# A change to a kernel

A Trainium2 kernel in raw Bass. Each change is traced through the code before it is run; then its result is given, and at the end why.

## The inputs

From the reference program:

~~~python
D_MODEL = 1024
BATCH = 1
SEQ = 512
DEPTH = 2
GRID_W = 64
CTX_LEN = 256
N_BRANCH = 4
BRANCH_W = D_MODEL // 2
GDN_HEADS = 4
GDN_DK = BRANCH_W // GDN_HEADS
GDN_DV = BRANCH_W // GDN_HEADS
GDN_CONV = 4
GDN_CHUNK = 64
HY_W = BRANCH_W
HY_ORDER = 2
HY_CONV = 3
HY_EMB = 33
HY_BANDS = (HY_EMB - 1) // 2
HY_FH = 64
HY_DECAY_TARGET = 1e-2
HY_FAST_PCT = 0.3
HY_SLOW_PCT = 1.5
HY_MIN_DECAY = math.log(HY_DECAY_TARGET) / HY_SLOW_PCT
HY_MAX_DECAY = math.log(HY_DECAY_TARGET) / HY_FAST_PCT
GQA_HEADS = 4
GQA_KV = 2
GQA_HD = BRANCH_W // GQA_HEADS
DIFF_HEADS = 4
DIFF_HD = BRANCH_W // DIFF_HEADS
DIFF_QK = DIFF_HD // 2
Q_BLOCK = 128
ROPE_THETA = 10000.0
EPS = 1e-6
ALPHA = (2.0 * DEPTH) ** 0.25
BETA = (8.0 * DEPTH) ** -0.25
N_IN = (3 * GDN_HEADS * GDN_DK + 4 * GDN_HEADS + BRANCH_W + 4 * HY_W + 2 * GQA_HEADS * GQA_HD + 2 * GQA_KV * GQA_HD
        + 4 * DIFF_HEADS * DIFF_QK + DIFF_HEADS * DIFF_HD + BRANCH_W + N_BRANCH * D_MODEL)
F32 = jnp.float32
~~~

The reference program's inputs, by name, type and shape:

~~~text
x: float32 [1, 512, 1024]
c: float32 [1, 1024]
ctx: float32 [1, 256, 1024]
c_ctx: float32 [1024]
w_ada: float32 [2, 1024, 3072]
b_ada: float32 [2, 3072]
w_in: float32 [2, 1024, 11792]
gdn_conv: float32 [2, 4, 1536]
gdn_a_log: float32 [2, 2, 4]
gdn_dt_bias: float32 [2, 2, 4]
gdn_norm: float32 [2, 128]
hy_conv: float32 [2, 3, 1536]
hy_w1: float32 [2, 33, 64]
hy_b1: float32 [2, 64]
hy_w2: float32 [2, 64, 64]
hy_b2: float32 [2, 64]
hy_w3: float32 [2, 64, 64]
hy_b3: float32 [2, 64]
hy_w4: float32 [2, 64, 2048]
hy_freq: float32 [2, 64]
hy_bias: float32 [2, 2, 512]
gqa_qn: float32 [2, 128]
gqa_kn: float32 [2, 128]
diff_lam: float32 [2, 4, 64]
diff_norm: float32 [2, 128]
w_br: float32 [2, 4, 512, 1024]
w_out: float32 [2, 1024, 1024]
ln_g: float32 [2, 1024]
ln_b: float32 [2, 1024]
~~~

## The kernel

This version passes the check below. Parts that the changes do not touch are left out, as marked.

~~~python
import math
from contextlib import ExitStack
import numpy as np
import concourse.bass as bass
from concourse import mybir
D = 1024
LAT, CTX = 512, 256
TOK = LAT + CTX
DEPTH = 2
BW = D // 2
HEADS, HD = 4, 128
KV = 2
# ... lines 13 to 16 left out
ALPHA = (2.0 * DEPTH) ** 0.25
P = 128
KT = D // P
LT, CT = LAT // P, CTX // P
NT = LT + CT
BT = BW // P
RAW, CONV = 3, 3
# ... lines 24 to 59 left out
def opening(l):
# ... lines 61 to 129 left out
    yield "nrm", 3, 0
    yield "turn", 0, 0
    for q in range(4):
        yield "ada", 1, q
        if q == 1:
            yield "sum", 5, 0
            yield "nrm", 4, 0
            yield "gain", 3, 0
    yield "nrm", 5, 0
    yield "gain", 4, 0
    yield "stat", 0, 0
    yield "turn", 1, 0
    for t in range(4):
        yield "tap", 0, t
        yield "ada", 2, t
        if t == 0:
            yield "gain", 5, 0
# ... lines 147 to 177 left out
            yield "put", 1, 0
            yield "blk", 1, 2
        if q == 2:
            yield "put", 1, 1
# ... lines 182 to 189 stand in the diff
                yield "out", 2 * h + n, q
# ... lines 191 to 220 stand in the diff
    s = []
    for kind, a, b in opening(l):
        if kind == "ada":
            s += [("ada", a, b)]
    for n, b in enumerate(BRANCHES):
        gates = [("w", O_MG + D * n + P * d) for d in range(8)]
# ... lines 227 to 249 left out
    return s
STREAM = [(l, *x) for l in range(DEPTH) for x in stream_of(l)]
IS_RAW = [x[1] == "ada" for x in STREAM]
CONV_AT = [i for i, r in enumerate(IS_RAW) if not r]
# ... lines 254 to 259 stand in the diff
LOW_AT = ((("product", 0), ("product", 1), ("apart", 2), ("together", 2)),
          (("product", 0), ("together", 0), ("apart", 1), ("product", 1), ("together", 1)))
IN_CHAIN = {HYENA_AT[l] + 7 + 8 * o + x: (l, o, *at) for l in range(DEPTH) for o in range(2)
            for x, at in enumerate(LOW_AT[l])}
CHAIN_LOW = {at: c for c, at in IN_CHAIN.items()}
LAYER_AT = [sum(x[0] < l for x in STREAM) for l in range(DEPTH)]
class Lane:
    def __init__(self, eng, sems):
        self.eng, self.sems = eng, sems
        self.made, self.due, self.pieces, self.owner = {}, {}, 0, {}
    def done(self, ins, name):
        ins.then_inc(self.sems[name], 1)
        self.made[name] = self.made.get(name, 0) + 1
    def own(self, name):
        self.eng.wait_ge(self.sems[name], self.made[name])
    def step(self, ins, name):
        self.done(ins, name)
        self.own(name)
    def take(self, name, n=1):
        self.due[name] = self.due.get(name, 0) + n
        self.eng.wait_ge(self.sems[name], self.due[name])
# ... lines 281 to 284 left out
    def piece(self):
        self.pieces += 1
        self.eng.wait_ge(self.sems["stream_used"], self.pieces)
    def skip(self, n):
        self.pieces += n
def trunk(nc, A, out):
    es = ExitStack()
    with es:
        def sb(name, shape, dt=f32, stack=es):
            return stack.enter_context(nc.sbuf_tensor("t_" + name, shape, dt))
        names = ("stream_used", "w_hi", "w_ready", "fence_pe", "fence_act", "fence_dve", "act_step", "dve_step",
                 "ada_silu", "ada_row", "ada_t", "ada_mod",
                 "f_mlp", "f_arg", "f_sin", "f_h4", "f_sd", "f_w4", "f_fo", "f_oc", "f_ev", "f_stage",
                 "ln_var", "ln_sd", "ln_n", "ln_x", "ln_t", "ln_u", "ln_split",
# ... lines 299 to 305 left out
                 "mg_sil", "mg_y", "mg_sg", "mg_br", "mg_acc", "gl_mm", "gl_ev",
# ... lines 307 to 310 left out
                 "wo_in", "wo_gb", "wo_gb_ok", "wo_t", "wo_h", "wo_x", "wo_g", "wo_out", "wo_end",
                 "ld_c", "ld_const", "ld_filter", "ld_par", "ld_h", "ld_part", "ld_ftab", "st_h")
        sems = {n: es.enter_context(nc.semaphore(n)) for n in names}
        bada_ld = [es.enter_context(nc.semaphore(f"bada_ld{i}")) for i in range(2)]
        raw_ld = [es.enter_context(nc.semaphore(f"raw_ld{i}")) for i in range(RAW)]
# ... lines 316 to 320 left out
        logits = nc.dram_tensor("gate_logits", (DEPTH, 4, KT + max(SCAN_SILU), P, TOK), f32, kind="Internal").ap()
        ps = es.enter_context(nc.psum_tensor("ps", [P, 8, 512], f32))
        ps_flat = ps[:, :, :].rearrange("p a b -> p (a b)")
        def inverse_at(st, j):
# ... lines 325 to 330 stand in the diff
            return ps[:, 2 * i:2 * i + 2, :].rearrange("p a b -> p (a b)")
        with ExitStack() as m:
            early = sb("early", [P, KT * TOK], stack=m)
# ... lines 334 to 339 stand in the diff
        acc_t = acc[:, :].rearrange("p (i d) -> p i d", i=NT)
        raw = sb("raw", [P, RAW, 1024])
        with ExitStack() as m:
            mask_f = sb("mask_f", [P, 2 * LEVELS * P], stack=m)
        whi, wlo = sb("whi", [P, CONV, 1024], f32r), sb("wlo", [P, CONV, 1024], f32r)
# ... lines 345 to 348 left out
        grow = sb("grow", [2, D])
        sel = sb("sel", [2, 2, P])
        cs = sb("cs", [P, KT, 2])
# ... lines 352 to 360 left out
        near = slice(0, 64), slice(64, P)
# ... lines 362 to 373 left out
        with ExitStack() as m:
# ... lines 375 to 379 left out
            craw = sb("craw", [P, KT, 2], stack=m)
# ... lines 381 to 390 left out
        with ExitStack() as m:
# ... lines 392 to 399 left out
            with ExitStack() as m2:
# ... lines 401 to 403 left out
                wab = sb("wab", [P, KT * 16], stack=m2)
                wab_hi, wab_lo = sb("wab_hi", [P, KT * 16], f32r, m2), sb("wab_lo", [P, KT * 16], f32r, m2)
# ... lines 406 to 444 left out
        with ExitStack() as m:
# ... lines 446 to 448 left out
            wmv = sb("wmv", [P, NT, 2], stack=m)
            wrs = sb("wrs", [P, NT], stack=m)
            sb("pad_wrs", [P, 416], stack=m)
            gb = sb("gb", [P, 2, D], stack=m)
            lng = sb("lng", [P, 2, D], stack=m)
# ... lines 454 to 456 left out
        htile = oT[:, :, :].rearrange("p a b -> p (a b)").rearrange("p (i d) -> p i d", i=3)
# ... lines 458 to 493 left out
        def out_bank(l, h, n, x):
            return 3 * n + x if l == 0 else 4 * h + 2 * n + x
        def mixed(k, w):
            if k < EARLY:
                return ma_hi[:, k, w], ma_lo[:, k, w]
            return mb_hi[:, k - EARLY, w], mb_lo[:, k - EARLY, w]
# ... lines 500 to 549 left out
        def _(sp):
            at, spectra = [0], [0]
            def load(dst, src, name):
                sp.dma_start(dst, src).then_inc(sems[name], 16)
            def pieces(n):
                for _ in range(n):
                    s = at[0]
                    if s >= RAW:
                        if IS_RAW[s - RAW]:
                            sp.wait_ge(sems["stream_used"], s - RAW + 1)
                        else:
                            sp.wait_ge(sems["w_ready"], CONV_OF[s - RAW] + 1)
                    sp.dma_start(raw[:, s % RAW, :], source(STREAM[s])).then_inc(raw_ld[s % RAW], 16)
                    at[0] += 1
            def class_table(dst, name):
                x = A["fwd"][0].rearrange("(q r) (c k f) -> q r c k f", r=CLASS, c=2, k=LT)
                for k in range(LT):
                    load(dst[32 * k:32 * k + 32, :, :, :], x[:, :, :, k, :], name)
            def parity_table(dst, name):
                x = A["fwd"][4][:, 0:2 * CTX].rearrange("p (c t f) -> p c t f", c=2, t=CT)
                y = dst.rearrange("p (r c f) -> p r c f", r=2, c=2)
# ... lines 571 to 583 left out
            def fenced(n):
                for w in ("pe", "act", "dve"):
                    sp.wait_ge(sems["fence_" + w], n)
            def spectrum(l, st, o, m):
                i = spectra[0]
                if i >= 2:
                    sp.wait_ge(sems["hy_h"], i - 1)
                for a in range(2):
                    if st:
                        sp.dma_start(hring[:, i % 2, :, a, :], A["hs"][l, st, o, a]).then_inc(hs_ld[i % 2], 16)
                    else:
                        x = A["hs"][l, st, o, :, :, a, m * 256:m * 256 + 256].rearrange("g p w -> p g w")
                        y = hring[:, i % 2, a, :, :].rearrange("p b w -> p (b w)").rearrange("p (g w) -> p g w", g=4)
                        sp.dma_start(y, x).then_inc(hs_ld[i % 2], 16)
                spectra[0] += 1
            def skip_tile(l, i):
                n = (NT if l else 0) + i
                if i >= 3:
                    sp.wait_ge(sems["wo_h"], n - 2)
                sp.dma_start(htile[:, n % 3, :], residual(l, i)).then_inc(ht_ld[n % 3], 16)
            def outputs(l):
# ... lines 605 to 613 stand in the diff
                for a, b in segs(l == 0):
                    u = stored[0]
                    sp.wait_ge(sems["gl_ev"], u + 1)
                    stage = (g_gst, h_gst, a_gst, a_gst)[n]
                    sp.dma_start(logits[l, n, j, :, a:b], stage[:, u % 2, 0:b - a]).then_inc(gl_st[u % 2], 16)
                    stored[0] += 1
            def stored_by(n):
                for i in range(2):
                    sp.wait_ge(gl_st[i], 16 * ((n + 1 - i) // 2))
            def silu_loads(l):
                sp.wait_ge(sems["on_x"], 2 * NT * l + 1)
                stored_by(stored[0] - LAST_TILES * len(segs(l == 0)))
                w = TOK if l == 0 else LAT
                for j in range(SCAN_SILU[l]):
                    sp.dma_start(sil_s[:, j, 0:w], logits[l, 0, KT + j, :, 0:w]).then_inc(sems["ld_c"], 16)
            def gate_loads(l, n):
# ... lines 630 to 632 left out
                for d in range(KT):
                    if d < WOVEN:
                        sp.dma_start(sg[:, d, 0:w], logits[l, n, d, :, 0:w]).then_inc(sg_ld[d // 4], 16)
                    pieces(1 if d >= x else 0)
                pieces(1)
# ... lines 638 to 643 left out
            def open_loads(l):
                for kind, a, b in opening(l):
                    if kind == "ada" and (a, b) in ((0, 3), (1, 0), (2, 0), (3, 0), (4, 0), (5, 0)):
                        if a >= 2:
                            sp.wait_ge(sems["ada_row"], 6 * l + a - 1)
                        elif a == 0 and l:
                            sp.wait_ge(sems["wo_t"], 2 * NT)
                        sp.dma_start(bada[:, a % 2, :], A["b_ada"][l][:, a * 512:(a + 1) * 512]).then_inc(bada_ld[a % 2], 16)
                    if kind == "ada" and (a, b) == (3, 1) and l == 0:
                        parity_table(fctab, "ld_c")
                    if kind == "ada" and (a, b) == ((2, 0) if l else (4, 1)):
                        if l:
                            sp.wait_ge(sems["wo_h"], NT)
                        class_table(ftab, "ld_ftab")
                    if kind == "ada":
                        pieces(1)
            for l in range(DEPTH):
# ... lines 661 to 664 left out
                pieces(3)
                fenced(f0 + 2)
                load(wab[:, :], A["w_ab"][l], "ld_part")
                pieces(12)
                for j in (*range(5), *range(KT, KT + SCAN_SILU[l]), 5, 6):
                    pieces(1)
# ... lines 671 to 675 left out
                for i in range(2):
                    sp.wait_ge(hs_st[i], 16 * HS_DONE[l])
                coming = [(st, o, m) for o in range(2) for kind, st, m in convolution(l, o) if kind == "fwd"]
                order, half, used, due = [], 0, 4, []
                for o in range(2):
                    for kind, st, m in convolution(l, o):
                        if kind == "next":
                            used += 1
                        if kind == "inv":
                            due.append((used, "spectrum"))
                        if kind == "gate":
                            for _ in range(m):
                                half += 1
                                if half % 2 == 0:
                                    used += 1
                                    due.append((used, "gate"))
                    used += 2
                tables, tile = transform_tables(l), 0
                for n in range(12 + WOVEN):
                    pieces(1)
# ... lines 696 to 700 left out
                    while due and due[0][0] <= n + 3 - RAW - CONV + 2:
# ... lines 702 to 716 left out
                pieces(8)
                for j in range(WOVEN):
                    pieces(1)
# ... lines 720 to 724 left out
                pieces(12)
                for j in range(WOVEN):
                    pieces(1)
# ... lines 728 to 731 left out
                pieces(2)
                if l + 1 < DEPTH:
                    layer_inputs(l + 1)
                    for dst, src in filter_inputs(l + 1):
                        load(dst, src, "ld_filter")
                load(lng[:, :, :], A["ln"][l], "ld_part")
                if l:
                    sp.wait_ge(sems["st_h"], 16 * NT)
# ... lines 740 to 751 stand in the diff
                if c in IN_CHAIN:
                    continue
# ... lines 754 to 761 stand in the diff
                        pool.wait_ge(sems["wo_g"], i + 1)
                        pool.tensor_tensor(acc_t[:, i, :], acc_t[:, i, :], lng[:, 1, :], ALU.add)\
                            .then_inc(sems["wo_out"], 1)
        @block.tensor
        def _(pe):
            ln = Lane(pe, sems)
            at, nslot, spectra, freed, owner = [0], [0], [0], {}, {}
            def claim(*banks):
                for b in banks:
                    if b in owner:
                        name, n = owner.pop(b)
                        pe.wait_ge(sems[name], n)
            def lend(name, *banks):
                freed[name] = freed.get(name, 0) + 1
                for b in banks:
                    owner[b] = (name, freed[name])
            def piece():
                s = at[0]
                at[0] += 1
                if IS_RAW[s]:
                    pe.wait_ge(raw_ld[s % RAW], RAW_DUE[s])
# ... lines 783 to 789 stand in the diff
                return pe.matmul(o, ll, rh, start=False, stop=last)
            def heads(bank, lhs, rhs):
                for h in range(HEADS):
                    c = slice(h * P, (h + 1) * P)
                    last = pe.matmul(ps[:, bank, c], lhs(h, c), rhs(h, c), start=True, stop=True)
                return last
            def small_blocks(bank, lhs, rhs, whole=False):
                for h in range(HEADS):
                    for k in range(4):
                        r, c = slice(32 * k, 32 * k + 32), slice(h * 64 + 32 * (k % 2), h * 64 + 32 * (k % 2) + 32)
                        a = slice(h * P + 32 * k, h * P + 32 * k + 32) if whole else c
                        last = pe.matmul(ps[r, bank, c], lhs[r, a], rhs[r, c], start=True, stop=True)
                return last
            def blocks(bank, lhs, rhs, apart=None, whole=False, lv=LEVELS):
                if lv <= IN_DVE:
                    return small_blocks(bank, lhs, rhs, whole)
                for h in range(HEADS):
                    c = slice(h * 64, h * 64 + 64)
                    for k in range(2) if apart is None else (apart,):
                        m = k if apart is None else 1 - k
                        a = slice(h * P + near[m].start, h * P + near[m].stop) if whole else c
                        last = pe.matmul(ps[near[m], bank, c], lhs[near[k], a], rhs[near[k], c], start=True, stop=True)
                return last
            def turn(bank, src):
                for h in range(HEADS):
                    last = pe.transpose(ps[:, bank, h * P:(h + 1) * P], src[:, h * P:(h + 1) * P], ident)
                return last
            def project(full, reader, first=False):
# ... lines 818 to 820 left out
                hi, lo = piece()
                for k in range(KT):
                    if first:
                        ln.take("ln_split")
                    for a, b in segs(full):
                        last = mm3(slot(i)[:, a:b], hi[:, k * P:(k + 1) * P], lo[:, k * P:(k + 1) * P],
                                   u_hi[:, k, a:b], u_lo[:, k, a:b], k == 0, k == KT - 1)
                ln.done(last, "stream_used")
                lend(reader, 2 * i, 2 * i + 1)
            def gate_steps(l, banks, n=WOVEN):
                x = 0
                for j in range(n):
                    hi, lo = piece()
                    for a, b in segs(l == 0):
                        bank = banks[x % len(banks)]
                        x += 1
                        claim(bank)
                        for k in range(KT):
                            last = mm3(ps[:, bank, 0:b - a], hi[:, k * P:(k + 1) * P], lo[:, k * P:(k + 1) * P],
                                       u_hi[:, k, a:b], u_lo[:, k, a:b], k == 0, k == KT - 1)
                            if k == KT - 1:
                                ln.done(last, "stream_used" if x % len(segs(l == 0)) == 0 else "gl_mm")
                                lend("gl_ev", bank)
# ... lines 844 to 852 left out
            def between(l, main, steps, phases, tiles_in):
                n = 0
                for p, _ in enumerate(main):
                    while n < halves_by(l, p + 1, phases, tiles_in):
                        for _ in range(KT // 2):
# ... lines 858 to 1160 left out
            def merge(l, n):
# ... lines 1162 to 1168 left out
                for p in range(4):
                    hi, lo = piece()
# ... lines 1171 to 1180 left out
            def hyena(l):
# ... lines 1182 to 1189 left out
                def forward(m):
                    for lo, name, reader in ((2, "f_fo", "hy_oc"), (0, "f_ev", "hy_ps")):
                        at = forward_at(0, m) + lo
# ... lines 1193 to 1274 left out
            def attend(l, diff):
# ... lines 1276 to 1307 left out
                def scores(n):
                    h, q = its[n]
                    ka, kb = keys(q)
                    for c in range(nh):
                        i = (n * nh + c) % 2
                        claim(2 * i, 2 * i + 1)
                        r = slice(64 * c, 64 * c + 64) if diff else slice(0, P)
# ... lines 1315 to 1345 left out
                def main():
# ... lines 1347 to 1357 left out
                        yield
                        if n:
                            weigh(n - 1)
                        yield
# ... lines 1362 to 1368 stand in the diff
                            for n in range(2):
                                claim(6 + n)
                                ln.done(pe.matmul(ps[:, 6 + n, :], sel[:, r, :], grow[:, n * 512:(n + 1) * 512],
                                                  start=True, stop=True), "wo_gb")
                                lend("wo_gb_ok", 6 + n)
                    if kind == "net":
                        network(l + 1, a, 3)
                    if kind == "out":
                        h, n = a // 2, a % 2
# ... lines 1378 to 1383 stand in the diff
                                claim(bank)
                            for kk in range(2):
                                k = 2 * b + kk
                                last = mm3(ps[:, bank, :], *mixed(k, slice(i * P, (i + 1) * P)),
# ... lines 1388 to 1393 stand in the diff
            for l in range(DEPTH):
                open_layer(l)
                fence(ln, "pe")
# ... lines 1397 to 1419 left out
        def _(act):
            ln = Lane(act, sems)
            nslot, stage, high, units, odd, used = [0], [0], [0], [0], [0], [0]
            def split_next():
                c = high[0]
# ... lines 1425 to 1431 stand in the diff
                    if c >= CONV and CONV_AT[c - CONV] >= used[0]:
                        return
                    if any(IS_RAW[x] for x in range(used[0], s - RAW + 1)):
# ... lines 1435 to 1442 left out
            def gate_evacs(l, banks, stage, n=WOVEN):
                x = 0
                for j in range(n):
                    for a, b in segs(l == 0):
                        bank, u = banks[x % len(banks)], units[0]
# ... lines 1448 to 1456 left out
                        ln.done(run(stage[:, u % 2, 0:b - a], ps[:, bank, 0:b - a], ACT.Copy), "gl_ev")
# ... lines 1458 to 1460 left out
            def weave(l, main, evacs, phases, tiles_in):
                n = 0
                for p in range(phases):
                    while KT * (n + 1) <= steps_by(l, p, phases, tiles_in):
# ... lines 1465 to 1494 left out
            def deviation(v, r):
                ln.take("ln_var")
                ln.done(run(r, v, ACT.Sqrt, bias=eps), "ln_sd")
            def normed(i, r, n, name):
                ln.take("ln_n")
                ln.done(run(acc_t[:, i, :], acc_t[:, i, :], ACT.Identity, scale=r[:, i:i + 1], bias=nmr[:, n, i:i + 1]),
                        name)
            def open_layer(l):
# ... lines 1503 to 1508 left out
                for kind, a, b in opening(l):
                    if kind == "net":
                        sine(l, a)
                        if a == 0 and l == 0:
                            for dst, src in filter_inputs(l):
                                act.dma_start(dst, src).then_inc(sems["ld_filter"], 16)
                        if a == 1 and l == 0:
                            for dst, src in context_decays():
                                act.dma_start(dst, src).then_inc(sems["ld_par"], 16)
                        if a == 2 and l == 0:
                            act.dma_start(cst[:, 1:8, :], A["cst"][:, 1:8, :]).then_inc(sems["ld_c"], 16)
                            for dst, src in latent_decays():
                                act.dma_start(dst, src).then_inc(sems["ld_h"], 16)
                            for i in range(NT):
                                act.dma_start(acc_t[:, i, :], residual(l, i)).then_inc(sems["ld_h"], 16)
# ... lines 1524 to 1555 left out
                    if kind == "stat":
                        if l:
                            ln.take("wo_out")
                            act.dma_start(A["h1"][P * a:P * a + P, :], acc_t[:, a, :]).then_inc(sems["st_h"], 16)
# ... lines 1560 to 1562 left out
                    if kind == "unit":
                        if l and a == 0:
                            act.wait_ge(sems["st_h"], 16 * NT)
# ... lines 1566 to 1578 left out
            def gdn_project(l, evacs):
                def tok(j):
                    if j < 4:
                        return
                    h, dst = j % 4, ktok if j < 8 else vtok
# ... lines 1584 to 1729 left out
            def hyena(l):
# ... lines 1731 to 1736 left out
                def results(st, j):
                    t0, nt, parts = (LT, CT, 2) if st else (0, LT, CLASS)
# ... lines 1739 to 1926 left out
        def _(dve):
# ... lines 1928 to 1934 left out
            def tt(o, a, b, op):
                return dve.tensor_tensor(o, a, b, op)
# ... lines 1937 to 1940 left out
            def stt(o, a, s, b, op0, op1):
                return dve.scalar_tensor_tensor(out=o, in0=a, scalar=s, in1=b, op0=op0, op1=op1)
            def step(ins):
                ln.step(ins, "dve_step")
            def split(x, hi, lo, name):
                step(dve.tensor_copy(hi, x))
                ln.done(tt(lo, x, hi.bitcast(f32), ALU.subtract), name)
# ... lines 1948 to 1952 left out
            def reduced(l, at_slot):
# ... lines 1954 to 1961 left out
                step(ts(k, k, MAGIC, None, ALU.subtract))
                for c in TWO_PI_PARTS:
                    step(stt(a, k, -c, a, ALU.mult, ALU.add))
                ln.done(ts(a, a, 3.1415925, -3.1415925, ALU.min, ALU.max), "f_arg")
            def row(l, n):
                dve.wait_ge(bada_ld[n % 2], 16 * (3 * l + n // 2 + 1))
                dst = mrow[:, n % 2, :] if n < 4 else grow[:, (n - 4) * 512:(n - 3) * 512]
                ln.done(tt(dst, ps[0:2, 6 + n % 2, :], bada[:, n % 2, :], ALU.add), "ada_row")
# ... lines 1970 to 1976 left out
            def unit_factors(v, r, i, n):
                ln.take("ln_sd")
                step(dve.reciprocal(r[:, i:i + 1], r[:, i:i + 1]))
                ln.done(ts(nmr[:, n, i:i + 1], v[:, i, 0:1], r[:, i:i + 1], -1.0, ALU.mult, ALU.mult), "ln_n")
            def summed(l, i):
                n = (NT if l else 0) + i
                dve.wait_ge(ht_ld[n % 3], 16 * (n // 3 + 1))
                ln.step(stt(acc_t[:, i, :], htile[:, n % 3, :], ALPHA, acc_t[:, i, :], ALU.mult, ALU.add), "wo_h")
                layer_stats(acc_t[:, i, :], wst[:, i, :, :], wmv[:, i, :], "ln_var")
            def evacuated(l, i, b, h, x):
                c = slice(b * 512, (b + 1) * 512)
                ln.done(tt(acc_t[:, i, c], ps[:, out_bank(l, h, b, x), :], gb[:, 0 if i < LT else 1, c], ALU.mult), "wo_t")
            def part_summed(l, i, b):
                c = slice(b * 512, (b + 1) * 512)
# ... lines 1991 to 2007 stand in the diff
                tt(w[near[0], :, 0, :], w[near[0], :, 0, :], w[near[0], :, 1, :], ALU.add)
                ln.done(tt(w[near[1], :, 0, :], w[near[1], :, 0, :], w[near[1], :, 1, :], ALU.subtract), "f_w4")
            def open_layer(l):
                g = groups(l)
                dve.wait_ge(sems["ld_par"], 160 if l else 48)
                def taps(x, t):
# ... lines 2014 to 2022 left out
                    if t == 0:
                        ln.own("f_sd")
                        step(tt(row0, y[0:1, 0, :], y[0:1, 1, :], ALU.add))
                        step(stt(y[0:1, 0, :], row0, 0.5, hyb[:, o * BW:(o + 1) * BW], ALU.mult, ALU.add))
                        step(ts(y[0:1, 1, :], row0, 0.5, None, ALU.mult))
                for kind, a, b in opening(l):
# ... lines 2029 to 2048 left out
                    if kind == "blk":
# ... lines 2050 to 2058 left out
                        if st:
                            stt(h[:, 1, :], slot(0), c, h[:, 0, :], ALU.mult, ALU.subtract)
                            ln.step(stt(h[:, 0, :], slot(0), c, h[:, 0, :], ALU.mult, ALU.add), "f_stage")
                        elif b == 0:
                            if l and a == 0:
                                dve.wait_ge(sems["wo_out"], NT)
                            stt(eb[:, 0, :], slot(0), c, hx, ALU.mult, ALU.add)
                            ln.step(stt(eb[:, 1, :], slot(0), c, hx, ALU.mult, ALU.subtract), "hy_ps")
                        else:
                            stt(h[:, 0, :], slot(0), c, eb[:, b - 1, :], ALU.mult, ALU.add)
                            ln.step(stt(h[:, 1, :], slot(0), -c, eb[:, b - 1, :], ALU.mult, ALU.add), "f_stage")
                    if kind == "sum":
                        summed(l - 1, a)
# ... lines 2072 to 2078 stand in the diff
                        elif a == 0:
                            dve.wait_ge(sems["ld_h"], 16 * (NT + 17))
                        layer_stats(acc_t[:, a, :], bst[:, a, :, :], mv[:, a, :], "ln_var")
                    if kind == "unit":
                        unit_factors(mv, rstd, a, 1)
                    if kind == "u":
                        ln.take("ln_u")
                        split(uf[:, a % 2, :], u_hi[:, a, :], u_lo[:, a, :], "ln_split")
            def conv(s, cv, full, taps, c0, signal):
                ln.take("cv_tap")
                todo = [(a, b, x) for x in range(taps) if x != 1 for a, b in segs(full)]
                for n, (a, b, x) in enumerate(todo):
                    w = par[:, c0 + x:c0 + x + 1]
                    if x == 0:
                        ins = stt(cv[:, a + 1:b], s[:, a:b - 1], w, cv[:, a + 1:b], ALU.mult, ALU.add)
                    else:
                        ins = stt(cv[:, a:b - x + 1], s[:, a + x - 1:b], w, cv[:, a:b - x + 1], ALU.mult, ALU.add)
# ... lines 2096 to 2099 left out
            def gdn_project(l):
# ... lines 2101 to 2104 left out
                def late(j):
                    if j < 4:
                        ln.take("q_sum")
                        t = tiles(full)
                        dst = ssq[:, 0, :].rearrange("p (t h) -> p t h", h=HEADS)[:, 0:t, j]
                        ln.done(dve.tensor_copy(dst, ps[:, 4 + 2 * (j % 2), 0:t]), "q_sum_ok")
# ... lines 2111 to 2123 left out
                def log_decay():
                    dve.wait_ge(sems["ab_act"], l + 1)
                    step(ts(g[5], g[4], 2.0, None, ALU.add))
                    step(dve.reciprocal(g[5], g[5]))
# ... lines 2128 to 2134 left out
                    step(stt(g[9], g[9], 2.0, g[3], ALU.mult, ALU.add))
# ... lines 2136 to 2337 left out
            def hyena(l):
                full = l == 0
                w = width(full)
                def low(at):
# ... lines 2342 to 2344 left out
                    dve.wait_ge(sems["w_ready"], c)
                    dve.wait_ge(sems["w_hi"], c + 1)
                    tt(wlo[:, c % CONV, :], raw[:, CONV_AT[c] % RAW, :], whi[:, c % CONV, :].bitcast(f32),
                       ALU.subtract).then_inc(sems["w_ready"], 1)
# ... lines 2349 to 2372 left out
                for o in range(2):
# ... lines 2374 to 2420 left out
                    for j in range(2):
                        dst = oT[:, j, 0:w] if o else hcv[:, j, 0:w]
# ... lines 2423 to 2429 left out
            def attend(l, diff):
# ... lines 2431 to 2445 left out
                for j in range(nqk):
                    dst = (aq if j < 4 else ak)[:, j % 4, :]
# ... lines 2448 to 2473 left out
                if diff:
                    ln.take("at_ssd")
                    lam_init = 0.8 - 0.6 * math.exp(-0.3 * l)
                    step(tt(lam[:, 4:5], lam[:, 3:4], lam[:, 2:3], ALU.subtract))
                    step(ts(lam[:, 5:6], lam[:, 4:5], lam_init, None, ALU.subtract))
                    step(ts(lam[:, 6:7], par[:, PAR_DN:PAR_DN + 1], 1.0 - lam_init, None, ALU.mult))
                else:
                    ln.own("at_qk")
                    ln.done(dve.tensor_copy(amx[:, 0, 0:1], asc[:, 0, 0:1]), "at_ssq")
                    ln.take("at_ssd")
                    step(dve.reciprocal(asc[:, 1, :], asc[:, 1, :]))
# ... lines 2485 to 2497 left out
                def normalise(n):
                    h, q = its[n]
                    nk = keys(q)[1] - keys(q)[0]
                    for c in range(nh):
# ... lines 2502 to 2505 left out
                        step(dve.reciprocal(r, amx[:, 1, i % 4:i % 4 + 1]))
                        if c:
                            step(ts(r, r, lam[:, 5:6], None, ALU.mult))
                            ln.done(stt(p0, p1, r, p0, ALU.mult, ALU.add), "at_norm")
# ... lines 2510 to 2513 left out
                def results(n):
                    h, q = its[n]
                    ln.take("at_pv")
                    dst = atok[:, q, h * P:(h + 1) * P] if diff else oT[:, h, q * P:(q + 1) * P]
                    ln.done(dve.tensor_copy(dst, ps[:, 6, 0:P]), "at_o")
# ... lines 2519 to 2527 left out
                ln.own("at_o")
            def project_out(l):
                full = l == 0
                w = width(full)
                for k in range(EARLY, KT):
                    split(acc_f[:, k, 0:w], *mixed(k, slice(0, w)), "wo_in")
                ln.own("wo_in")
                if l + 1 < DEPTH:
                    dve.wait_ge(sems["ld_par"], 160)
                for kind, a, b in projecting(l):
# ... lines 2538 to 2540 left out
                        sum_weights(l + 1)
                    if kind == "out" and b < 3:
                        ln.skip(1)
# ... lines 2544 to 2556 stand in the diff
                            evacuated(l, i, b, a, x)
                        if b:
                            ln.own("wo_t")
                            dve.wait_ge(sems["ld_part"], 16 * (4 * l + 4))
                    if kind == "sum":
                        summed(l, a)
# ... lines 2563 to 2569 stand in the diff
                gdn_project(l)
                gdn_scan(l)
                out_norm(l, gtok, ssq, grp[:, 0, 0, :])
                fence(ln, "dve")
# ... lines 2574 to 2589 left out
def shape_tables():
# ... lines 2591 to 2623 left out
    lo, hi = math.log(1e-2) / 1.5, math.log(1e-2) / 0.3
    deltas = np.abs(np.linspace(lo, hi, BW, dtype=f))
    for n in (LAT, CTX):
# ... lines 2627 to 2629 left out
        zs.append(np.concatenate([tm[:, None], np.cos(ang), -np.sin(ang)], -1))
        ds.append(np.exp(-tm[:, None] * deltas))
# ... lines 2632 to 2692 left out
~~~

## The check

Each version is built for the chip and then run in the instruction-level simulator with its race detector on. The run must end, and the outputs must be finite and agree with the reference within bounds. A version can fail by a data race, a semaphore race, a deadlock, NaN or inf, wrong values, a read of memory that it has not written, or a refusal by the build. The simulator fills memory that was never written with NaN and refuses most reads of bytes that still belong to an earlier tile. The race detector takes semaphore waits and drains, with what follows from them, as order. Queue order serves between TensorE's matmuls and transposes, except in the row-tile case below; on another engine it does not order a compute instruction's write after an earlier compute instruction's read, whatever the distance. It also counts as data races, when nothing orders them, two engines on one PSUM bank and 32-partition quadrant, reads included; two matmuls from different row tiles of one tiling mode into one bank and quadrant; and two Pool instructions in which different Q7 cores both read or both write the same 16 partitions, the cores being counted from each operand's start partition. A wait on an engine's compute instruction covers its earlier compute instructions. Most reads of SBUF or PSUM bytes last written under another tensor's name are refused, padding included.

## Change 1, to the kernel above

~~~diff
--- before.py
+++ after.py
@@ -182,8 +182,25 @@
     for q in range(4, 8):
         yield "u", q, 0
 def projecting(l):
-    if l == 0:
-        nets = {0: 0, 3: 1, 5: 2}
+    if l:
+        for n in range(2):
+            for q in range(4):
+                yield "out", n, q
+                if n == 0 and q == 0:
+                    yield "gb", 0, 0
+            yield "evac", 0, n
+            yield "part", 0, n
+            yield "part", 1, n
+        for i in range(2, LT):
+            for n in range(2):
+                yield "held", i, n
+                if i == 2 or n == 0:
+                    yield "end", 2 * i + n - 4, 0
+                yield "free", i, n
+                yield "part", i, n
+        yield "end", 3, 0
+        return
+    nets = {0: 0, 3: 1, 5: 2}
     for h in range(2):
         for n in range(2):
             for q in range(4):
@@ -191,30 +208,17 @@
                 at = 4 * n + q
                 if h == 0 and at == 0:
                     yield "gb", 0, 0
-                if l == 0 and h == 0 and at in nets:
+                if h == 0 and at in nets:
                     yield "net", nets[at], 0
-                if l == 0 and h == 0 and at == 1:
+                if h == 0 and at == 1:
                     yield "w4", 0, 0
-                if h and at < (3 if l == 0 else 2):
+                if h and at < 3:
                     yield "sum", at, 0
-                if h and 1 <= at < (4 if l == 0 else 3):
+                if h and 1 <= at < 4:
                     yield "nrm", at - 1, 0
-                if h and 2 <= at < (5 if l == 0 else 4):
+                if h and 2 <= at < 5:
                     yield "gain", at - 2, 0
             yield "evac", h, n
-            if l and h and n == 0:
-                yield "part", 2, 0
-                yield "part", 3, 0
-    if l:
-        yield "end", 2, 1
-        yield "part", 2, 1
-        yield "end", 3, 1
-        yield "nrm", 2, 0
-        yield "part", 3, 1
-        yield "nrm", 3, 0
-        yield "gain", 2, 0
-        yield "gain", 3, 0
-        yield "add", 3, 0
 def halves(l):
     return ((0, 1, 2), (3, 4, 5)) if l == 0 else ((0, 1), (2, 3))
 def stream_of(l):
@@ -254,6 +258,8 @@
 CONV_OF = {s: c for c, s in enumerate(CONV_AT)}
 RAW_DUE = [16 * (s // RAW + 1) for s in range(len(STREAM))]
 FILTER_LOADS = 2 + LT * LT + 2 * CT
+HELD = 5
+OUT_AT = CONV_OF[STREAM.index((DEPTH - 1, "out", 0, 0))]
 CLASS = 4
 AT_CLASS = ((0, 1), (6, 5), (2, 3), (4, 7))
 HYENA_AT = [CONV_OF[STREAM.index((l, "w", O_HY + 1024))] for l in range(DEPTH)]
@@ -325,6 +331,11 @@
             return 6 * 512 + j * CTX if st else (4 + j) * 512
         def rows_of(i):
             return P if i == 2 else 64
+        def conv_slot(c):
+            x = c - OUT_AT
+            if 0 <= x < HELD:
+                return u_hi_flat[:, 1024 * x:1024 * x + 1024], u_lo_flat[:, 1024 * x:1024 * x + 1024]
+            return whi[:, c % CONV, :], wlo[:, c % CONV, :]
         def forward_at(st, m):
             return 0 if st or m else 4
         def slot(i):
@@ -334,6 +345,8 @@
         u_hi = sb("u_hi", [P, KT, TOK], f32r)
         with ExitStack() as m:
             u_lo = sb("u_lo", [P, KT, TOK], f32r, m)
+        u_hi_flat = u_hi[:, :, :].rearrange("p k t -> p (k t)")
+        u_lo_flat = u_lo[:, :, :].rearrange("p k t -> p (k t)")
         net = sb("net", [P, KT * TOK])
         acc = sb("acc", [P, KT * TOK])
         acc_f = acc[:, :].rearrange("p (k t) -> p k t", k=KT)
@@ -605,9 +618,12 @@
                 for i in range(tiles(l == 0)):
                     dst = A["h1"] if l == 0 else out
                     if l and i == LT - 1:
-                        sp.wait_ge(sems["wo_end"], 1)
-                    else:
-                        sp.wait_ge(sems["wo_out"], (NT if l else 0) + i + 1)
+                        for n in range(2):
+                            c = slice(512 * n, 512 * n + 512)
+                            sp.wait_ge(sems["wo_end"], n + 1)
+                            sp.dma_start(dst[P * i:P * i + P, c], acc_t[:, i, c]).then_inc(sems["st_h"], 16)
+                        continue
+                    sp.wait_ge(sems["wo_out"], (NT if l else 0) + i + 1)
                     sp.dma_start(dst[P * i:P * i + P, :], acc_t[:, i, :]).then_inc(sems["st_h"], 16)
             stored = [0]
             def gate_stores(l, n, j):
@@ -740,12 +756,12 @@
                 pieces(3)
                 for i in range(3):
                     skip_tile(l, i)
-                pieces(5)
+                pieces(0 if l else 5)
                 for i in range(3, tiles(l == 0)):
                     skip_tile(l, i)
-                pieces(3)
+                pieces(0 if l else 3)
             outputs(DEPTH - 1)
-            sp.wait_ge(sems["st_h"], 16 * (NT + LT))
+            sp.wait_ge(sems["st_h"], 16 * (NT + LT + 1))
         @block.gpsimd
         def _(pool):
             for c, s in enumerate(CONV_AT):
@@ -754,8 +770,9 @@
                 if c - 1 in IN_CHAIN:
                     pool.wait_ge(sems["w_ready"], c)
                 pool.wait_ge(sems["w_hi"], c + 1)
-                pool.tensor_tensor(wlo[:, c % CONV, :], raw[:, s % RAW, :], whi[:, c % CONV, :].bitcast(f32),
-                                   ALU.subtract).then_inc(sems["w_ready"], 1)
+                hi, lo = conv_slot(c)
+                pool.tensor_tensor(lo, raw[:, s % RAW, :], hi.bitcast(f32), ALU.subtract)\
+                    .then_inc(sems["w_ready"], 1)
                 l = STREAM[s][0]
                 if l == 0 and STREAM[s + 1][0] != l:
                     for i in range(NT):
@@ -783,7 +800,7 @@
                     return raw[:, s % RAW, :], None
                 c = CONV_OF[s]
                 pe.wait_ge(sems["w_ready"], c + 1)
-                return whi[:, c % CONV, :], wlo[:, c % CONV, :]
+                return conv_slot(c)
             def mm3(o, lh, ll, rh, rl, first, last):
                 pe.matmul(o, lh, rh, start=first, stop=False)
                 pe.matmul(o, lh, rl, start=False, stop=False)
@@ -1362,7 +1379,7 @@
                     weigh(len(its) - 1)
                 between(l, main(), gate_steps(l, (7,)), 3 * len(its) + 2, WOVEN - (LAST_TILES if diff else 0))
             def project_out(l):
-                full = l == 0
+                full, kept = l == 0, []
                 for kind, a, b in projecting(l):
                     if kind == "gb":
                         for r in range(2 if full else 1):
@@ -1378,6 +1395,7 @@
                         if a == 0:
                             ln.take("wo_in", 2)
                         hi, lo = piece()
+                        kept.append((hi, lo))
                         for x, i in enumerate(halves(l)[h]):
                             bank = out_bank(l, h, n, x)
                             if b == 0:
@@ -1388,6 +1406,17 @@
                                            hi[:, kk * 512:(kk + 1) * 512], lo[:, kk * 512:(kk + 1) * 512],
                                            k == 0, k == KT - 1)
                         ln.done(last, "stream_used")
+                    if kind == "held":
+                        bank = out_bank(l, 1, b, a - 2)
+                        claim(bank)
+                        for k in range(KT):
+                            hi, lo = kept[4 * b + k // 2]
+                            c = slice(k % 2 * 512, k % 2 * 512 + 512)
+                            last = mm3(ps[:, bank, :], *mixed(k, slice(a * P, (a + 1) * P)), hi[:, c], lo[:, c],
+                                       k == 0, k == KT - 1)
+                        ln.done(last, "mg_br")
+                    if kind == "free":
+                        lend("wo_t", out_bank(l, 1, b, a - 2))
                     if kind == "evac":
                         for x in range(len(halves(l)[a])):
                             lend("wo_t", out_bank(l, a, b, x))
@@ -1425,7 +1454,7 @@
                 high[0] += 1
                 s = CONV_AT[c]
                 act.wait_ge(raw_ld[s % RAW], RAW_DUE[s])
-                act.activation(whi[:, c % CONV, :], raw[:, s % RAW, :], ACT.Copy).then_inc(sems["w_hi"], 1)
+                act.activation(conv_slot(c)[0], raw[:, s % RAW, :], ACT.Copy).then_inc(sems["w_hi"], 1)
             def splits_due():
                 while high[0] < len(CONV_AT):
                     c, s = high[0], CONV_AT[high[0]]
@@ -1991,17 +2020,25 @@
                 n = NT + i
                 dve.wait_ge(ht_ld[n % 3], 16 * (n // 3 + 1))
                 ln.own("wo_t")
-                step(stt(acc_t[:, i, c], htile[:, n % 3, c], ALPHA, acc_t[:, i, c], ALU.mult, ALU.add))
+                x = stt(acc_t[:, i, c], htile[:, n % 3, c], ALPHA, acc_t[:, i, c], ALU.mult, ALU.add)
+                ln.step(x, "wo_h" if b else "dve_step")
                 step(dve.bn_stats(wst[:, i, b, :], acc_t[:, i, c]))
                 if b:
                     ln.done(dve.bn_aggr(wmv[:, i, :], wst[:, i, :, :]), "ln_var")
-            def gained(l, i):
+            def gained(i):
                 ln.take("wo_x")
                 x = acc_t[:, i, :]
                 ln.done(tt(x, x, lng[:, 0, :], ALU.mult), "wo_g")
-                if l and i < LT - 1:
-                    ln.own("wo_g")
-                    ln.done(tt(x, x, lng[:, 1, :], ALU.add), "wo_out")
+            def ended(i):
+                x = acc_t[:, i, :]
+                step(stt(x, x, wmv[:, i, 0:1], lng[:, 0, :], ALU.subtract, ALU.mult))
+                ln.take("ln_sd")
+                step(dve.reciprocal(wrs[:, i:i + 1], wrs[:, i:i + 1]))
+                parts = 2 if i == LT - 1 else 1
+                for n in range(parts):
+                    c = slice(n * D // parts, (n + 1) * D // parts)
+                    ln.done(stt(x[:, c], x[:, c], wrs[:, i:i + 1], lng[:, 1, c], ALU.mult, ALU.add),
+                            "wo_end" if parts > 1 else "wo_out")
             def sum_weights(l):
                 dve.wait_ge(sems["ld_filter"], 16 * (24 if l else 2))
                 w = w4.rearrange("p (o e w) -> p o e w", o=2, e=2)
@@ -2072,7 +2109,7 @@
                     if kind == "nrm":
                         unit_factors(wmv, wrs, a, 0)
                     if kind == "gain":
-                        gained(l - 1, a)
+                        gained(a)
                     if kind == "stat":
                         if l:
                             ln.take("wo_out")
@@ -2544,13 +2581,13 @@
                     if kind == "out" and b == 3:
                         ln.piece()
                     if kind == "end":
+                        ended(a)
+                    if kind == "free":
+                        ln.take("mg_br")
                         evacuated(l, a, b, 1, a - 2)
                     if kind == "part":
                         part_summed(l, a, b)
-                    if kind == "add":
-                        ln.own("wo_g")
-                        ln.done(tt(acc_t[:, a, :], acc_t[:, a, :], lng[:, 1, :], ALU.add), "wo_end")
-                    if kind == "evac" and not (l and a and b):
+                    if kind == "evac":
                         if a == 0 and b == 0:
                             ln.take("wo_gb_ok", 4 if full else 2)
                         for x, i in enumerate(halves(l)[a]):
@@ -2563,7 +2600,7 @@
                     if kind == "nrm":
                         unit_factors(wmv, wrs, a, 0)
                     if kind == "gain":
-                        gained(l, a)
+                        gained(a)
             for l in range(DEPTH):
                 open_layer(l)
                 fence(ln, "dve")
~~~

### Trace

Step 1. Inventory, in diff order.
- `projecting`: layer 1 gets a new schedule: 8 "out" pieces, then "held", "end", "free", "part". Layer 0 is only simplified.
- `HELD`, `OUT_AT`: constants.
- `conv_slot`, `u_hi_flat`, `u_lo_flat`: layer 1 output pieces 0 to 4 go into `u_hi`/`u_lo`, the rest into `whi`/`wlo`.
- `outputs`: the last tile is stored in two halves on `wo_end` 1 and 2.
- SP: `pieces(0 if l else 5)` and `pieces(0 if l else 3)`; final `st_h` wait 16 * (NT + LT + 1).
- Pool and PE `piece` use `conv_slot`.
- PE `project_out`: `kept`, "held" with `mg_br`, "free" with a `wo_t` lend.
- ACT split uses `conv_slot`.
- DVE: `part_summed` signals `wo_h`; `gained` is reduced; `ended` is new; "free" takes `mg_br`; "add" is removed.

Step 2. Piece counts. Layer 0 has 2*2*4 = 16 "out" pieces; SP runs three ahead and then issues 2+3+5+3 = 13, so 3+13 = 16. Layer 1 has 2*4 = 8, and 3+2+3+0+0 = 8. The rest of `stream_of` is left out, but the loader agrees with eight.

Step 3. Slots. Each flat tensor has 8*768 = 6144 columns. Held pieces x = 0..4 take 0..5119, in bounds. Pieces 5, 6, 7 take three different values of `c % CONV`, and nothing follows them, so all eight survive until "held". The f32r type matches that of `whi`. Raw slots are still released through `w_ready`, and ACT's splits still advance, because PE gives `stream_used` in the first pass.

Step 4. Do the splits overwrite `u_hi` while a gate matmul still reads it? ACT writes piece c only when piece c-3 is used (`CONV_AT[c - CONV] >= used[0]` returns). Whether a gate piece lies among the last two before `OUT_AT` is in left-out lines of `stream_of` and `merge`, as are ACT's own waits there. The placement of `mb_hi` is left out too. No finding can rest on these.

Step 5. Aliasing. `net` is allocated after the scope of `u_lo` closes, so it can share those bytes. In the printed schedule, layer 1 yields no "net", and both the Pool write and the PE read use the name `u_lo`. No refusal follows.

Step 6. PSUM banks in layer 1. `out_bank` gives 4*h + 2*n + x. The first half uses banks 0,1 and then 2,3. Held (2,0) uses 4, (2,1) uses 6, (3,0) uses 5, (3,1) uses 7. Banks 6 and 7 were lent to `wo_gb_ok`, and `claim(bank)` waits for that. DVE increments `wo_t` twice per evac, then once per "free"; PE's lends follow the same order, so the counts match.

Step 7. `mg_br`: PE increments once per "held" on the last matmul; DVE does `ln.take("mg_br")` before `evacuated`. Held (2,0) precedes free (2,0), and PE needs nothing from "end". No cycle appears. The layer 1 merge's remaining use of that name is hidden.

Step 8. Skip tiles. `skip_tile(1, 3)` has n = 9 and waits `wo_h` >= 7. Layer 0 gives 6, and part (0,1) gives the seventh, after its read of `htile[:, 0, :]`. Part (3,0) comes later, so the ring moves.

Step 9. Stores. `wo_out` reaches NT+1, +2, +3 for tiles 0..2, and `wo_end` reaches 1 and 2 for the halves of tile 3. `st_h` receives 6+3+2 = 11 stores, equal to NT+LT+1.

Step 10. Arithmetic in `ended`: (x - mean) * gamma, then * 1/std + beta. This is the layer norm. ACT must produce `ln_sd` for each `ln_var`; its handler for "part" is left out.

Step 11. DVE order around `ended`. Is `wmv[:, i, 0:1]` ordered after its writer? The writer is the end of `part_summed`: `ln.done(dve.bn_aggr(wmv[:, i, :], wst[:, i, :, :]), "ln_var")`. `done` only increments; it does not wait. The reader is the first line of `ended`: `step(stt(x, x, wmv[:, i, 0:1], lng[:, 0, :], ...))`, whose wait comes after the instruction. `ln.take("ln_sd")` comes only after that too.

Step 12. Tiles 0 and 1. After aggr(0), part (1,1) issues `step` instructions whose waits cover the earlier aggr. End 0 is therefore ordered. Aggr(1) is followed by end 0 with its steps, then by part (2,0); end 1 is ordered as well.

Step 13. Tile 2. The generator gives, for i = 2, n = 1: held, end 1, free (2,1), part (2,1). For i = 3, n = 0: held (3,0), end 2*3+0-4 = 2. The printed DVE branches do nothing for "held". So `bn_aggr` into `wmv[:, 2, :]` is followed at once by the `stt` that reads `wmv[:, 2, 0:1]`, with no wait between. The `step` after `bn_stats` in `part_summed` precedes the aggr and does not cover it.

Step 14. Tile 3. `part 3, 1` is followed directly by `yield "end", 3, 0`: the same gap. The removed path went through `unit_factors`, which starts with `ln.take("ln_sd")`; that wait on ACT's square root, itself after `ln_var`, ordered the read of `v[:, i, 0:1]`. The new first `stt` was placed ahead of it.

Step 15. Does queue order save it? On the Trainium skill's VectorE page (VectorE: DVE Perf Modes), the DRAIN does not make a same-engine read-after-write safe, and a [P,1] statistic consumed as the next op's scalar operand was measured stale. Only TensorE gets queue order from the check. The passing code also puts a `step` or a take between dependent VectorE operations. A hidden wait would have to sit in the few unprinted lines of the loop; the shown part and end branches have none.

Step 16. Weighing. The missing order between `bn_aggr` and the mean read in `ended(2)`, repeated in `ended(3)`, exists on every schedule. The overwrite of `u_hi` from step 4 stays open, and would also be a data race. Bank, slot and store counts close. The forecast is a data race on `wmv`.

Verdict before the run: it fails with a data race (chance of passing: 10 in 100).

### Result

The version failed with a data race.

~~~text
RaceCondition: Single-core race (core 0)
READ(t_wmv) without proper synchronization with prior op WRITE(t_wmv) which is DVE instruction #2775, but this READ is only synchronized with DVE instructions through #2774.
Prior Instruction I-29345 : DVE BNStatsAggregate wait:S[dve_step]>=985 out=[dt.float32@t_wmv_set+4:[[12, 128], [1, 2]]] in=[dt.float32@t_wst_set+24:[[72, 128], [1, 12]]]  update:S[ln_var]++1
Current Instruction I-29346 : DVE TensorScalarPtr out=[dt.float32@t_acc_set+2048:[[6144, 128], [1, 1024]]] in=[dt.float32@t_acc_set+2048:[[6144, 128], [1, 1024]], dt.float32@t_wmv_set+4:[[12, 128], [1, 1]], dt.float32@t_lng_set:[[2048, 128], [1, 1024]]] op0=AluOpType.subtract reverse0=False op1=AluOpType.mult reverse1=False apply_transpose=False is_tensor_scalar_addr=False is_scalar_tensor_tensor=True is_tensor_tensor_scan=False negate_second_output=False  update:S[dve_step]++1
~~~

## Trying a fix

Steps 11, 13 and 14 found this fault: write #2775 on `t_wmv` is the `bn_aggr` signalling `ln_var`, I-29346 is the first `stt` of `ended`, reading its mean, and offset +4 is element 1, counting 4 per tile if offsets are bytes, else tile 2. One own wait in `ended` serves both tiles.

~~~diff
--- before.py
+++ after.py
@@ -2032,4 +2032,5 @@
             def ended(i):
                 x = acc_t[:, i, :]
+                ln.own("ln_var")
                 step(stt(x, x, wmv[:, i, 0:1], lng[:, 0, :], ALU.subtract, ALU.mult))
                 ln.take("ln_sd")
~~~

The wait covers every `ln_var` increment that VectorE has recorded, so the aggregate of the tile is finished before its mean is read, in every call of `ended`. It adds no increment and waits only for work already issued, so no count or cycle changes. It rests on the left-out `layer_stats` likely signalling through `ln.done`. The half stores of tile 3 and the left-out ACT branches after this point are the remaining risk. Chance of passing: 86 in 100.

The patched version passed the check.

The pass confirms that the wait orders the mean's read after the aggregate. The patched version was not run on a chip. The patch cures the fault and keeps the change; `end 0` now also waits for tile 1's aggregate. "counting 4 per tile if offsets are bytes" is false: a tile of `t_wmv` holds two fp32 values, which would be 8 bytes. The offsets count elements, so 4 starts tile 2, the try's other reading. That `layer_stats` signals through `ln.done` was a guess at left-out lines.

## Why change 1 failed

By the check's rule, a same-engine read-after-write on VectorE needs a wait or a drain before the reader that covers the writer; a wait on a later VectorE compute instruction, or on another engine's work that itself waited for the writer, also covers it. Before the change, `unit_factors` took `ln_sd` before reading the mean, and ScalarE's square root had itself taken `ln_var`. The Trainium skill's VectorE page supports harm on a chip: with no semaphore, a [P,1] statistic used as the next op's scalar was read stale. It measured `tensor_reduce`; this `bn_aggr` pair was not run on a chip.

The trace in hindsight. The trace's forecast was right, and by the real cause. Step 13 decided it, and step 12 correctly cleared tiles 0 and 1. Recounted: banks 4, 6, 5, 7, the `wo_h` wait of 7 and the 11 stores all hold. Step 14's second instance, tile 3, has the same gap in the failing version; the patched version closes it with the same line. Steps 4, 5, 7 and 10 leaned on left-out lines. The patched version keeps `conv_slot`, `kept` and the new `projecting`, so the simulator accepts the overwrite of `u_hi` and the `ln_sd` supply; the printed lines still do not show what orders them.

To carry over. When a fused VectorE operation replaces a path that began with a semaphore wait, check that each of its reads of just-written data, scalar operands included, still follows a wait or a drain that covers the writer, directly or through later work, since a wait placed after the read does not order it.
